# A change to a kernel

A Trainium2 kernel in Tile. Each change is traced through the code before it is run; then its result is given, and at the end why.

## The inputs

From the reference program:

~~~python
D_MODEL = 1024
BATCH = 1
SEQ = 2048
DEPTH = 1
MIX_WIDTH = D_MODEL
FOURIER_WIDTH = MIX_WIDTH // 2
FOURIER_GROUPS = 8
FOURIER_GROUP_DIM = FOURIER_WIDTH // FOURIER_GROUPS
HYENA_WIDTH = MIX_WIDTH - FOURIER_WIDTH
HYENA_ORDER = 2
SHORT_CONV = 3
POS_BANDS = 16
POS_EMB_DIM = 1 + 2 * POS_BANDS
FILTER_HIDDEN = 64
FILTER_INNER_LAYERS = 2
N_DIRECTIONS = 2
IN_WIDTH = FOURIER_WIDTH + (HYENA_ORDER + 1) * HYENA_WIDTH
D_FF = 4 * D_MODEL
DECAY_TARGET = 1e-2
FAST_DECAY_PCT = 0.3
SLOW_DECAY_PCT = 1.5
MAX_DECAY = math.log(DECAY_TARGET) / FAST_DECAY_PCT
MIN_DECAY = math.log(DECAY_TARGET) / SLOW_DECAY_PCT
EPS = 1e-5
kernel_name = 'hybrid_fnet_hyena_parallel_block'
_drawn_inputs = setup_inputs
def setup_inputs(seed: int = 0) -> dict:
    key = jax.random.key(seed)
    ks = jax.random.split(key, 20)
    f32 = jnp.float32
    def nrm(k, shape, scale):
        return jax.random.normal(k, shape, f32) * scale
    def gain(k, shape):
        return 1.0 + 0.02 * jax.random.normal(k, shape, f32)
    return {
        'x': jax.random.normal(ks[0], (BATCH, SEQ, D_MODEL), f32),
        'g_mix': gain(ks[1], (DEPTH, D_MODEL)),
        'w_in': nrm(ks[2], (DEPTH, D_MODEL, IN_WIDTH), D_MODEL ** -0.5),
        'conv_w': nrm(ks[3], (DEPTH, SHORT_CONV, (HYENA_ORDER + 1) * HYENA_WIDTH), SHORT_CONV ** -0.5),
        'conv_b': nrm(ks[4], (DEPTH, (HYENA_ORDER + 1) * HYENA_WIDTH), 0.01),
        'filt_w0': nrm(ks[5], (DEPTH, POS_EMB_DIM, FILTER_HIDDEN), POS_EMB_DIM ** -0.5),
        'filt_b0': nrm(ks[6], (DEPTH, FILTER_HIDDEN), 0.1),
        'filt_w_inner': nrm(ks[7], (DEPTH, FILTER_INNER_LAYERS, FILTER_HIDDEN, FILTER_HIDDEN), FILTER_HIDDEN ** -0.5),
        'filt_b_inner': nrm(ks[8], (DEPTH, FILTER_INNER_LAYERS, FILTER_HIDDEN), 0.1),
        'filt_freq': gain(ks[9], (DEPTH, FILTER_HIDDEN)),
        'filt_w_out': nrm(ks[10], (DEPTH, FILTER_HIDDEN, HYENA_ORDER * N_DIRECTIONS * HYENA_WIDTH), FILTER_HIDDEN ** -0.5),
        'long_d': nrm(ks[11], (DEPTH, HYENA_ORDER, HYENA_WIDTH), 0.1),
        'g_fourier': gain(ks[12], (DEPTH, FOURIER_WIDTH)),
        'g_hyena': gain(ks[13], (DEPTH, HYENA_WIDTH)),
        'w_out': nrm(ks[14], (DEPTH, MIX_WIDTH, D_MODEL), MIX_WIDTH ** -0.5),
        'g_mlp': gain(ks[15], (DEPTH, D_MODEL)),
        'w_fc1': nrm(ks[16], (DEPTH, D_MODEL, D_FF), D_MODEL ** -0.5),
        'w_fc2': nrm(ks[17], (DEPTH, D_FF, D_MODEL), D_FF ** -0.5),
        'g_final': gain(ks[18], (D_MODEL,)),
    }
def setup_inputs(seed=0):
    import zlib
    import numpy as np
    out = dict(_drawn_inputs(seed))
    spreads = {}
    factors = {'g_fourier': 5.386, 'g_hyena': 5.459, 'g_mlp': 3.789, 'g_final': 2.909}
    for name, (base, spread) in spreads.items():
        noise = np.random.default_rng([zlib.crc32(name.encode()), seed]).standard_normal(out[name].shape)
        drawn = base * np.exp(spread * noise) if base else spread * noise
        out[name] = __import__('jax').numpy.asarray(drawn.astype(out[name].dtype))
    for name, factor in factors.items():
        out[name] = (out[name] * factor).astype(out[name].dtype)
    return out
~~~

## The kernel

This version passes the check below. Parts that the changes do not touch are left out, as marked.

~~~python
import math
from contextlib import ExitStack
import numpy as np
import concourse.bass as bass
import concourse.tile as tile
from concourse import mybir
from concourse._compat import with_exitstack
F32 = mybir.dt.float32
FR = mybir.dt.float32r
BF16 = mybir.dt.bfloat16
AF = mybir.ActivationFunctionType
ALU = mybir.AluOpType
EPS = 1e-5
MAX_DECAY = math.log(1e-2) / 0.3
MIN_DECAY = math.log(1e-2) / 1.5
TAU = 2.0 * math.pi
MAGIC = 1.5 * 2.0**23
TAU_PARTS = (6.28125, 0.0019350051879882812, 3.019916e-07)
PI_IN = 3.1415925
def _tables():
    f32, f64 = np.float32, np.float64
    tau = 2.0 * np.pi
    T = {}
# ... lines 24 to 50 left out
    for sp in range(2):
# ... lines 52 to 85 left out
    FF = np.zeros((64, 2, 17, 2, 2, 64), f64)
# ... lines 87 to 91 left out
    R = np.zeros((2, 64, 128), f64)
# ... lines 93 to 102 left out
def _fourier_order():
    order = []
    for b in range(2):
        gs = range(4 * b, 4 * b + 4)
        order += [64 * g + k for g in gs for k in range(1, 32)]
        order += [64 * g + k for c in (gs[:2], gs[2:]) for k in (0, 32) for g in c]
        order += [64 * g + 64 - k for g in gs for k in range(1, 32)]
    return order
P = 128
NT = 16
ORDER = ("m1", "m2", "m6", "m5", "m7", "m3", "m4")
@with_exitstack
def hybrid_block(ctx: ExitStack, tc: tile.TileContext, A, out):
    nc = tc.nc
    DRAM, PSUM = bass.MemoryType.DRAM, bass.MemoryType.PSUM
    dram = ctx.enter_context(tc.tile_pool(name="dram", bufs=1, space=DRAM))
    def scratch(name, shape):
        return dram.tile(shape, F32, tag=name, name=name)
# ... lines 121 to 131 left out
    cpool = ctx.enter_context(tc.tile_pool(name="cpool", bufs=1))
    ps = ctx.enter_context(tc.tile_pool(name="ps", bufs=2, space=PSUM))
    small = ctx.enter_context(tc.tile_pool(name="small", bufs=8))
    def pool(name, side="left"):
        return tc.tile_pool(name=name, bufs=1, side=side, reuse_waits="tile")
    def pa(nm):
        return ps.tile([P, 512], F32, tag="a", name=nm, bufs=8)
    def load(pl, tag, shape, src, bufs=1):
        t = pl.tile(shape, F32, tag=tag, name=tag, bufs=bufs)
        nc.sync.dma_start(t, src)
        return t
    ident = load(cpool, "ident", [P, P], A["ident"])
    gmix = load(cpool, "gmix", [P, 8], A["g_mix"])
    ones = cpool.tile([P, P], F32, tag="ones", name="ones")
    nc.vector.memset(ones, 1.0)
    def split(hi, lo, src, scale=None, eng=None):
        if scale is None:
            nc.scalar.copy(hi, src)
            (eng or nc.vector).tensor_sub(lo, src, hi)
        else:
            nc.scalar.mul(hi, src, scale)
            nc.vector.scalar_tensor_tensor(out=lo, in0=src, scalar=scale, in1=hi, op0=ALU.mult, op1=ALU.subtract)
    def mm3(o, lh, ll, rh, rl, start, stop, more=False):
        nc.tensor.matmul(o, lhsT=lh, rhs=rh, start=start, stop=False, skip_group_check=more)
        nc.tensor.matmul(o, lhsT=lh, rhs=rl, start=False, stop=False, skip_group_check=more)
        nc.tensor.matmul(o, lhsT=ll, rhs=rh, start=False, stop=stop, skip_group_check=more)
    def rsqrt(v, pl, nm, keep=None):
        s, r = (pl.tile(list(v.shape), F32, tag=f"{a}_{nm}", name=f"{a}_{nm}") for a in ("sq", "rc"))
        q = pl.tile(list(v.shape), F32, tag=f"nw_{nm}{keep or ''}", name=f"nw_{nm}", bufs=keep)
# ... lines 161 to 172 left out
    def rms(src, width, junk, nm, keep=None):
        ssq = small.tile([P, 1], F32, tag="ssq", name=f"ssq_{nm}")
        nc.scalar.activation(junk, src, AF.Square, accum_out=ssq)
        v = small.tile([P, 1], F32, tag="var", name=f"v_{nm}")
        nc.vector.tensor_scalar(out=v, in0=ssq, scalar1=1.0 / width, scalar2=EPS, op0=ALU.mult, op1=ALU.add)
        return rsqrt(v, small, "s", keep)
    def transposed(src, nm):
        for b in (0, 4):
            pt = pa(f"pt_{nm}")
            for k in range(4):
                nc.tensor.transpose(pt[:, 128 * k : 128 * k + 128], src[:, 128 * (b + k) : 128 * (b + k) + 128], ident)
            yield b, pt.rearrange("p (k t) -> p k t", k=4)
    x_t = A["x"].rearrange("(p t) d -> p t d", t=NT)
    def fourier_weights(wp):
# ... lines 187 to 189 left out
        for k in range(9):
            if k < 8:
# ... lines 192 to 195 left out
                wt[k] = wp.tile([P, 4, 128], F32, tag="wt", name="wt", bufs=2)
                nc.scalar.copy(wt[k], p.rearrange("p (c d) -> p c d", c=4))
            if k:
# ... lines 199 to 201 left out
                wr = wp.tile([P, 512], F32, tag="wr", name="wr", bufs=2)
# ... lines 203 to 205 left out
    def filter_hidden(fh):
# ... lines 207 to 210 left out
        for half in range(2):
            cur = {}
            for layer in range(3):
                for q in (2 * half, 2 * half + 1):
# ... lines 215 to 218 left out
                    a = fh.tile([P, 512], F32, tag="arg", name="arg", bufs=2)
                    nc.vector.tensor_scalar(out=a, in0=p, scalar1=fb[:, layer : layer + 1], scalar2=fb[:, 3:4], op0=ALU.add, op1=ALU.mult)
                    n = fh.tile([P, 512], F32, tag="turn", name="turn")
# ... lines 222 to 226 left out
                    if layer < 2:
                        cur[q] = fh.tile([P, 512], F32, tag="hid", name="hid", bufs=2)
# ... lines 229 to 231 left out
                    emb = fh.tile([P, 8, P], F32, tag="emb", name="emb", bufs=2)
# ... lines 233 to 239 left out
    def weights_in(wp, sets, stage):
        w = {}
        for h, s in enumerate(sets):
            src = wfd if s < 0 else A["w_in"][:, (1536, 512, 1024)[s] : (1536, 512, 1024)[s] + 512]
            for k in range(8):
                hi, lo = (wp.tile([P, 512], FR, tag=f"{n}{h}{k}", name=f"{n}{h}{k}") for n in ("wh", "wl"))
                pl, tag, bufs = stage[(8 * h + k) % len(stage)]
                if tag != "xt":
                    t = pl.tile([P, 512], F32, tag=tag, name="st", bufs=bufs)
                    nc.sync.dma_start(t, src[128 * k : 128 * k + 128, :])
                elif k % 2 == 0:
                    two = pl.tile([P, 2, 512], F32, tag=tag, name="st2", bufs=bufs)
# ... lines 252 to 261 left out
    def project(ip, fx, cps, sets, uf):
# ... lines 263 to 265 left out
        def fetch(i):
            if uf is None and i < NT:
                t = order[i]
                xts[t] = fx.tile([P, 1024], F32, tag="xt", name="xt", bufs=2)
                for c in (slice(0, 512), slice(512, 1024)) if i == 0 else (slice(0, 1024),):
                    nc.sync.dma_start(xts[t][:, c], x_t[:, t, c])
        def norm(t, xt):
            junk = xt if t == 15 else ip.tile([P, 1024], BF16, tag="junk", name="junk")
            rx[t] = rms(xt, 1024, junk, "x", NT)
        def front(t):
            xh = ip.tile([P, 8, P], FR, tag="xh", name="xh", bufs=2)
            xl = ip.tile([P, 8, P], FR, tag="xl", name="xl", bufs=2)
            xc = ip.tile([P, 8, P], F32, tag="xc", name="xc", bufs=2)
# ... lines 279 to 290 left out
        def convolve(t, h, s, p, r):
            cp, cw = cps[h], cws[s]
            def term(j, tag, bufs):
                m = cp.tile([P, 512], F32, tag=f"{tag}_{h}", name=tag, bufs=bufs)
                nc.vector.scalar_tensor_tensor(out=m, in0=p, scalar=r, in1=cw[:, j, :], op0=ALU.mult, op1=ALU.mult)
                return m
            def neighbour(j, d):
                full = cp.tile([P, 512], F32, tag=f"m2_{h}", name="full")
                nc.scalar.mul(full, p, r)
                m = cp.tile([P, 512], F32, tag=f"nb{j}_{h}", name="nb")
# ... lines 301 to 309 left out
            def finish(acc, m, tt):
                nc.vector.tensor_add(acc, acc, m)
                nc.sync.dma_start(gd[s][:, tt, :], acc)
# ... lines 313 to 335 left out
        after = [[i + 1] if h == 0 and i < 15 else [] for i, h in parts]
        if uf is not None:
            after[1:3] = [], [2]
        for at, (i, h) in enumerate(parts):
# ... lines 340 to 366 left out
            if at % 2:
                yield
    def turned(dst, c, src):
        nc.vector.transpose(dst.rearrange("p c f e -> p c e f")[:, 8 * c : 8 * c + 8], src)
    def fourier(fp, uf, e1f, ffs):
        groups = [(0,)] + [(f, f + 1) for f in range(1, 17, 2)]
        G = fp.tile([P, 128, 32, 2], F32, tag="Gf", name="Gf")
# ... lines 374 to 379 left out
        def rows(i):
            n, p = len(groups[i]), pa("pf2")
            neg = fp.tile([P, 2, P], F32, tag="neg", name="neg", bufs=2)[:, 0:n]
# ... lines 383 to 398 left out
            sb = fp.tile([P, 2, 2, 62], F32, tag="sb", name="sb", bufs=2)[:, 0:n]
            nc.scalar.copy(sb, v[:, :, 132:256].rearrange("p s (c j) -> p s c j", c=2))
            row = fp.tile([P, 2, 388], F32, tag="row", name="row", bufs=2)[:, 0:n]
            def part(c, w):
                return row[:, :, c : c + 2 * w].rearrange("p s (c j) -> p s c j", c=2)
# ... lines 404 to 412 left out
    def filters(ctx, tp, fx, fp, gp, zp, zzs, norms, emb, wo, e1k, f2, dk8, tabs):
        e1h, e1l = (fp.tile([P, P], FR, tag=n, name=n) for n in ("e1h", "e1l"))
        split(e1h, e1l, e1k)
        longd = fp.tile([P, 8], F32, tag="longd", name="longd")
# ... lines 417 to 419 left out
        class Unit:
            def __init__(self, ct, n):
                self.ct, self.n = ct, n
            def generate(self, q):
                if q == 0:
                    i = units.index(self)
                    if i in (1, 4):
                        k = zp.tile([P, 2, 8, 32, 16], FR, tag="zz", name="k")
                        self.k = [k[:, j] for j in range(2)]
                    else:
                        self.k = [(sp if i in (2, 5, 7) else fp).tile([P, 8, 32, 16], FR, tag=n, name=n) for n in ("kh", "kl")]
                    self.acc = fp.tile([P, 4, 128], F32, tag="acc", name="acc", bufs=2)
# ... lines 432 to 438 left out
                for i in range(4):
                    nc.tensor.matmul(
                        p[:, 128 * i : 128 * i + 128], lhsT=emb[:, 4 * q + i, :], rhs=wo[:, self.n, 128 * self.ct : 128 * self.ct + 128], start=True, stop=True
                    )
                k4 = fp.tile([P, 4, 128], F32, tag="kt", name="kt", bufs=2)
                nc.vector.tensor_mul(k4, p.rearrange("p (l c) -> p l c", l=4), dec)
                if q == 0:
                    self.k0 = fp.tile([1, 128], F32, tag="k0", name="k0", bufs=2)
                    nc.vector.tensor_copy(self.k0, k4[0:1, 0, :])
                hi, lo = (t.rearrange("p c l j -> p l c j")[:, 4 * q : 4 * q + 4] for t in self.k)
                split(hi, lo, k4.rearrange("p l (c j) -> p l c j", c=8), None, nc.gpsimd if q % 2 and self is not units[7] else nc.vector)
                if q == 0:
                    nc.scalar.square(self.acc, k4)
                else:
                    sq = fp.tile([P, 4, 128], F32, tag="sqr", name="sqr", bufs=2)
# ... lines 454 to 458 left out
            def normalise(self):
                i = units.index(self)
                p = pa("psum_k")
                nc.tensor.matmul(p[:, 0:1], lhsT=self.acc[:, 0, :], rhs=ones[:, 0:1], start=True, stop=True)
                v = fp.tile([P, 1], F32, tag="vk", name="vk", bufs=2)
                nc.vector.tensor_scalar(out=v, in0=p[:, 0:1], scalar1=EPS, scalar2=None, op0=ALU.add)
                self.sc = rsqrt(v, fp, "k", 8)
                self.dk = fp.tile([P, 1], F32, tag="dk", name="dk", bufs=2)
                nc.vector.tensor_scalar(out=self.dk, in0=v, scalar1=self.sc, scalar2=longd[:, i : i + 1], op0=ALU.mult, op1=ALU.mult)
                if self.n:
                    both = fp.tile([P, 1], F32, tag="both", name="both", bufs=2)
                    nc.vector.tensor_scalar(out=both, in0=self.sc, scalar1=units[i - 4].sc, scalar2=None, op0=ALU.mult)
                    self.diag = fp.tile([P, 128], F32, tag="diag", name="diag")
                    nc.scalar.mul(self.diag, ident, both)
            def skip(self):
                p = pa("pdk")[0:1, 0:128]
                nc.tensor.matmul(p, lhsT=self.dk, rhs=ident, start=True, stop=False)
                nc.tensor.matmul(p, lhsT=ones[0:1, 0:1], rhs=self.k0, start=False, stop=True)
                hi, lo = (t[0:1, :, 0, :] for t in self.k)
                k0 = p.rearrange("p (c j) -> p c j", c=8)
                nc.scalar.copy(hi, k0)
                nc.vector.tensor_sub(lo, k0, hi)
                if self.n:
                    p = pa("pdiag")
                    nc.tensor.matmul(p[:, 0:128], lhsT=ones, rhs=self.diag, start=True, stop=True)
                    nc.scalar.copy(norms[:, self.ct], p[:, 0:128])
            def scale(self, q, eng):
                z = zzs[0][:, 4 * q : 4 * q + 4, 128 * self.ct : 128 * self.ct + 128]
                eng.tensor_mul(z, z, norms[:, self.ct : self.ct + 1, :].broadcast_to([P, 4, 128]))
            def stage1(self, c):
                if c == 0 and self is units[7]:
                    self.G = fp.tile([P, 64, 32, 2], F32, tag="kh", name="Gk")
                elif c == 0:
                    self.G = gp.tile([P, 64, 32, 2], F32, tag="Gk", name="Gk")
                p = pa("pk1")
                mm3(p, e1h, e1l, self.k[0][:, c], self.k[1][:, c], True, True)
                turned(self.G, c, p.rearrange("p (l c e) -> p c e l", c=8, e=2))
            def stage2(self, q):
                p = pa("pk2")
                for j in range(4):
                    nc.tensor.matmul(p[:, 128 * j : 128 * j + 128], lhsT=f2[:, 4 * q + j, :], rhs=self.G[:, :, 4 * q + j], start=True, stop=True)
                if q % 2 == 0:
                    self.ks = sp.tile([P, 8, 128], F32, tag="ks", name="ks", bufs=3)
                nc.scalar.copy(self.ks[:, 4 * (q % 2) : 4 * (q % 2) + 4, :], p.rearrange("p (f c) -> p f c", f=4))
                if q % 2:
                    dst = kd[self.ct][self.n].rearrange("h p s x -> (p s) h x")[:, :, 512 * q - 512 : 512 * q + 512]
                    nc.sync.dma_start(dst, self.ks.rearrange("p (h f) c -> p h (f c)", h=1).broadcast_to([P, 2, 1024]))
        units = [Unit(ct, n) for n in range(2) for ct in range(4)]
        decs = {}
        def decay(k):
            if k < 32:
                u, q = units[k // 4], 8 * (k % 4)
                pl, tag = (fx, "xt") if k >= 8 and k % 2 else (fp, "dec")
                decs[k] = pl.tile([P, 8, 128], F32, tag=tag, name="dec", bufs=2)
                nc.sync.dma_start(decs[k], A["decay"][u.ct][:, q : q + 8, :])
        for u in units[:2]:
            for q in range(8):
# ... lines 516 to 520 left out
                yield
        sp = ctx.enter_context(pool("spectra", "right"))
        GENERATE = [(3, 5, 7, 7, 9, 11, 13, 15)] * 5 + [(7, 8, 9, 10, 11, 12, 13, 15)]
        LOAD = {(5, 0): 0, (5, 8): 1, (6, 0): 2, (6, 8): 3}
        SCALE = {(6, 5): 0, (6, 6): 1, (6, 8): 2, (6, 9): 3, (6, 10): 4, (6, 11): 5, (7, 10): 6, (7, 12): 7}
        LAST = ((), (), (), (), (), (0, 1, 2), (3, 4, 5), (6, 7))
        for i, u in enumerate(units):
            new = units[i + 1] if i < 7 else None
            def others(step):
# ... lines 530 to 533 left out
                if (i, step) == (6, 5):
                    tabs.append(tp.tile([P, 32, P], F32, tag="emb", name="f2h"))
                    for f in range(0, 32, 8):
                        nc.sync.dma_start(tabs[0][:, f : f + 8], A["f2"][:, f : f + 8])
                if (i, step) in LOAD:
                    cs = slice(128 * LOAD[i, step], 128 * LOAD[i, step] + 128)
                    if not zzs:
                        zzs.append(zp.tile([P, NT, 512], F32, tag="zz", name="zz"))
# ... lines 542 to 561 left out
    def hyena(hp, wp, rp, zz, e1, b1, f2, a2, work):
        def big(nm):
            return (rp if nm == "W" else wp).tile([P, 64, 32, 2], F32, tag=nm, name=nm, bufs=1 if nm == "W" else 2)
        class Block:
            def __init__(self, n, ct):
                self.n, self.ct = n, ct
                self.cs = slice(128 * ct, 128 * ct + 128)
                self.y, self.ahead = {}, {}
            def load(self):
                self.xg = hp.tile([P, NT, 128], F32, tag="xg", name="xg", bufs=2)
                nc.sync.dma_start(self.xg, gd[1 + self.n][:, :, self.cs])
            def spectrum(self, q):
                if self is blocks[7] and q > 3:
                    if q == 4:
                        self.room = rp.tile([P, 4, 2, 4, 128], F32, tag="W", name="ks4")
                    ks = self.room[:, q - 4]
                else:
                    ks = hp.tile([P, 2, 4, 128], F32, tag="ks", name="ks", bufs=4)
                src = kd[self.ct][self.n].rearrange("h p s x -> (h p) s x")[:, :, 512 * q : 512 * q + 512]
                nc.sync.dma_start(ks.rearrange("p s f c -> p s (f c)"), src)
                if q == 0:
                    nc.scalar.copy(ks[64:65, 0, 0, :], ks[64:65, 1, 0, :])
                    for h in (0, 64):
                        nc.gpsimd.memset(ks[h : h + 1, 1, 0, :], 0.0)
                return ks
            def first(self, c):
                if c == 0:
                    self.G = big("G")
                p = pa("pz1")
                lo = 128 * self.ct + 16 * c
                for sp in range(2):
                    nc.tensor.matmul(p[:, 256 * sp : 256 * sp + 256], lhsT=e1[:, sp, :], rhs=zz[:, :, lo : lo + 16], start=True, stop=True)
                turned(self.G, c, p.rearrange("p (l c e) -> p c e l", c=8, e=2))
            def second(self, q):
                ks = self.ahead.pop(q) if q in self.ahead else self.spectrum(q)
                p = pa("pz2")
                for j in range(4):
                    nc.tensor.matmul(p[:, 128 * j : 128 * j + 128], lhsT=f2[:, 4 * q + j, :], rhs=self.G[:, :, 4 * q + j], start=True, stop=True)
                p3 = p.rearrange("p (f c) -> p f c", f=4)
                zs = hp.tile([P, 4, 128], F32, tag="zs", name="zs", bufs=4)
                nc.scalar.mul(zs[0:64], p3[64:128], -1.0)
                nc.scalar.copy(zs[64:128], p3[0:64])
                y = hp.tile([P, 4, 128], F32, tag="y", name="y", bufs=5)
                nc.vector.tensor_mul(y, p3, ks[:, 0])
                nc.gpsimd.tensor_mul(zs, zs, ks[:, 1])
                (nc.gpsimd if q in ((0, 1) if self is blocks[7] else (0, 1, 2, 3)) else nc.vector).tensor_add(y, y, zs)
                self.y[q] = y
            def inverse(self, q):
                if q == 0:
                    self.V = big("V")
                p = pa("pv")
                for j in range(4):
                    nc.tensor.matmul(p[:, 128 * j : 128 * j + 128], lhsT=a2[:, 4 * q + j, :], rhs=self.y[q][:, j, :], start=True, stop=True)
                nc.scalar.copy(self.V[:, :, 4 * q : 4 * q + 4].rearrange("p c f e -> p f c e"), p.rearrange("p (f c e) -> p f c e", f=4, e=2))
            def turn(self, c):
                if c == 0:
                    self.W = big("G" if self is blocks[6] else "W")
                turned(self.W, c, self.V.rearrange("p c f e -> p c e f")[:, 8 * c : 8 * c + 8])
            def gate(self, q):
                p = pa("pb")
                for sp in range(2):
                    h = slice(64 * sp, 64 * sp + 64)
                    rows = self.W[:, :, 16 * sp + 4 * q : 16 * sp + 4 * q + 4].rearrange("p c l e -> p l c e")
                    nc.tensor.matmul(p[h], lhsT=b1[:, h], rhs=rows, start=True, stop=True)
                nc.vector.tensor_mul(
                    zz[:, 4 * q : 4 * q + 4, self.cs], p.rearrange("p (t c) -> p t c", t=4), self.xg[:, 4 * q : 4 * q + 4, :]
                )
        LAG = 3
        TURNS = ((0,), (1,), (2, 3), (4, 5), (6, 7))
        LAST = ((0,), (1, 2), (3, 4), (5, 6), (7,))
        FIRSTS = ((0, 1), (2, 3), (4,), (5,), (6,), (7,), (), ())
        blocks = [Block(n, ct) for n in range(2) for ct in range(4)]
        for k in range(4):
            blocks[0].ahead[k] = blocks[0].spectrum(k)
            nc.sync.dma_start(a2[:, 8 * k : 8 * k + 8], A["a2"][:, 8 * k : 8 * k + 8])
        for c in range(8):
            blocks[0].first(c)
        for i in range(8):
            cur, old, older, new = (blocks[j] if 0 <= j < 8 else None for j in (i, i - 1, i - 2, i + 1))
            for q in range(8):
                if new and q == 7:
                    new.ahead[0] = new.spectrum(0)
                cur.second(q)
                if older and q == 1:
                    for k in range(4):
                        older.gate(k)
# ... lines 648 to 669 left out
                if new:
                    for c in FIRSTS[q]:
                        new.first(c)
        old, older = blocks[7], blocks[6]
        for q in range(8 - LAG, 8):
            old.inverse(q)
# ... lines 676 to 692 left out
    class Out:
        def __init__(self, wp, zp, zz, gy):
            self.wp, self.zp, self.zz, self.gy, self.w, self.begun = wp, zp, zz, gy, [], {}
            self.raw, self.r = {}, {}
        def load(self, hp, k):
            self.raw[k] = hp.tile([P, 2, 4, 128], F32, tag="ks", name="ost", bufs=4).rearrange("p s f c -> p (s f c)")
            nc.sync.dma_start(self.raw[k], A["w_out"][128 * k : 128 * k + 128, :])
        def weights(self, hp, k):
            if k not in self.raw:
                self.load(hp, k)
            if k % 2 == 0:
                n = "GVGV"[k // 2]
                self.pair = self.wp.tile([P, 32, 128], F32, tag=n, name=n, bufs=2).bitcast(FR).rearrange("p (n f) c -> p n (f c)", n=4)
            hi, lo = (self.pair[:, 2 * (k % 2) + j, :] for j in range(2))
            split(hi, lo, self.raw[k], self.gy[:, k : k + 1])
            self.w.append((hi, lo))
        def fourier_rows(self, t, pl, tag, bufs, late=None):
            yf = pl.tile([P, 4, P], F32, tag=tag, name="yf", bufs=bufs)
            if late is not None:
                nc.scalar.copy(yf[:, 0, 0:1], late)
            src = yfd.rearrange("(b q) f c -> q f b c", b=2)
            dst = yf.rearrange("p (b n) c -> p b (n c)", b=2)
            nc.sync.dma_start(dst[0:64], src[:, t, :, 0:256])
            nc.sync.dma_start(dst[64:128], src[:, 16 - t, :, 132:388] if t else src[:, 16, :, 0:256])
            return yf.rearrange("p n c -> p (n c)")
        def parts(self, yn, yh, yl, t=0):
            pt = pa("pt_y")
            for k in range(4):
                nc.tensor.transpose(pt[:, 128 * k : 128 * k + 128], yn[:, 128 * k : 128 * k + 128], turn if t else ident)
            split(yh, yl, pt.rearrange("p (k t) -> p k t", k=4))
            return yh, yl
        def norms(self, hp):
            for t in tokens[0:2]:
                junk = hp.tile([P, 512], BF16, tag="yjunk", name="yjunk")
                self.r[t] = rms(self.zz[:, t, :], 512, junk, "h")
        def multiply(self, p, parts, g, h):
            cols = slice(512 * h, 512 * h + 512)
            for k in range(4):
                w = self.w[4 * g + k]
                mm3(p, parts[0][:, k, :], parts[1][:, k, :], w[0][:, cols], w[1][:, cols], g == 0 and k == 0, g == 1 and k == 3)
        def ahead(self, hp, late):
# ... lines 734 to 737 left out
            for y in rows:
                junk = hp.tile([P, 512], BF16, tag="yjunk", name="yjunk")
                nc.scalar.mul(y, y, rms(y, 512, junk, "f"))
            yield
            for t, yn in zip(tokens, rows):
                fronts.append(self.parts(yn, *(hp.tile([P, 4, P], F32, tag="y", name=n, bufs=5).bitcast(FR) for n in ("yh", "yl")), t))
            yield
            for t, f in zip(tokens, fronts):
                self.begun[t] = [pa("po") for _ in range(2)]
                for h in range(2):
                    self.multiply(self.begun[t][h], f, 0, h)
                yield
    tokens = [8 * blk + j + 4 * h for blk in range(2) for j in range(4) for h in range(2)]
    def project_out(op, work, rp, b):
        quarter = [P, 4, P]
        for tag, shape, dt, bufs in (
# ... lines 754 to 760 left out
            ("es1", quarter, F32, 1),
            *((f"ea{h}{n}", quarter, FR, 1) for n in ("m1", "m2") for h in "hl"),
            ("oyn", [P, 512], F32, 2),
            ("oyf", quarter, F32, 2),
# ... lines 765 to 767 left out
        ):
            op.tile(shape, dt, tag=tag, name=tag, bufs=bufs)
        def front(t):
            r = []
            for g in range(2):
                if g == 0 and t in work.begun:
                    r.append(None)
                    continue
                y = work.zz[:, t, :] if g else work.fourier_rows(t, op, "oyf", 2)
                yn = op.tile([P, 512], F32, tag="oyn", name="oyn", bufs=2)
                yh, yl = (op.tile([P, 4, P], FR, tag=n, name=n, bufs=4) for n in ("oyh", "oyl"))
                nc.scalar.mul(yn, y, work.r[t] if g and t in work.r else rms(y, 512, yn, "fh"[g]))
                r.append(work.parts(yn, yh, yl, 0 if g else t))
            return r
        def back(t, f, z):
            xt = op.tile([P, 1024], F32, tag="oxt", name="oxt", bufs=2)
            nc.sync.dma_start(xt, x_t[:, t, :])
            x2 = op.tile([P, 1024], F32, tag="ox2", name="ox2", bufs=2)
# ... lines 786 to 796 left out
        def rows_up(x2, wait=()):
            hm = op.tile([P, 1024], F32, tag="hm", name="hm")
            r = rms(x2, 1024, hm, "m")
            nc.vector.scalar_tensor_tensor(out=hm, in0=x2, scalar=r, in1=gml, op0=ALU.mult, op1=ALU.mult)
            for t in wait:
                nc.scalar.copy(t[:, 0:4:2, 0:1], hm[:, 0:2].rearrange("p (k f) -> p k f", k=2))
            dst = op.tile([P, 8, P], F32, tag="raw", name="raw", bufs=3)
            for b, pt in transposed(hm, "m"):
                nc.scalar.copy(dst[:, b : b + 4], pt)
            return dst
        def combine(blk, j, left, right):
            b11, b21, b12, b22 = left[:, 0:4], left[:, 4:8], right[:, 0:4], right[:, 4:8]
            t1, t2, t3, t4 = (op.tile([P, 4, P], F32, tag="tb", name=n, bufs=4) for n in ("t1", "t2", "t3", "t4"))
            eng = nc.vector if 4 * blk + j == 7 else nc.gpsimd
            eng.tensor_sub(t1, b12, b11)
            eng.tensor_sub(t2, b22, t1)
            eng.tensor_sub(t3, b22, b12)
            eng.tensor_sub(t4, b21, t2)
            for n, src in {"m1": b11, "m2": b21, "m3": b22, "m4": t4, "m5": t1, "m6": t2, "m7": t3}.items():
                nc.sync.dma_start(bd[blk][n][:, :, 128 * j : 128 * j + 128], src)
        fronts, old, left = [front(t) for t in tokens[0:3]], None, None
        early = {}
        for i in range(NT + 1):
            if i == 11:
                wa, wb = fc1_weights(rp, 0, 0, old[:, 0:1])
                a11, a12 = wa[:, 0:4], wa[:, 4:8]
                sums = [op.tile([P, 4, P], F32, tag=f"es{j}", name=f"es{j}") for j in range(2)] + [a11, a12]
                for n, src in (("m1", a11), ("m2", a12), ("m5", sums[0]), ("m6", sums[1])):
                    if n == "m5":
                        fc1_sums(nc.gpsimd, wa, wb, sums)
                    early[n] = [op.tile([P, 4, P], FR, tag=f"ea{h}{n}", name=f"ea{h}{n}") for h in "hl"]
                    split(*early[n], src, None, nc.gpsimd)
            if i == 15:
                zf = work.zp.tile([P, NT, 512], FR, tag="zz", name="zf")
                for n, j in (("m1", 0), ("m2", 8)):
                    b[n] = zf[:, j : j + 4], zf[:, j + 4 : j + 8]
                    fc1_tokens(b, 0, n)
            if i < NT:
                x2 = back(tokens[i], *fronts.pop(0))
            else:
                begun = [pa("p1u"), pa("p1m")]
                for p, n in zip(begun, ("m1", "m2")):
                    fc1_product(p, early[n], b[n], True)
                following = fc1_weights(rp, 1, 1)
                ahead = {}
                for n, tag, src in (("m1", "oyn", following[0][:, 0:4]), ("m2", "oyf", following[0][:, 4:8])):
                    ahead[n] = [op.tile([P, 4, P], FR, tag=tag, name=f"eb{h}{n}", bufs=2) for h in "hl"]
                    split(*ahead[n], src)
                for n, tag in (("m5", "G"), ("m6", "V"), ("m3", "G"), ("m7", "V")):
                    t = work.wp.tile([P, 32, 128], F32, tag=tag, name=f"b{n}", bufs=2).bitcast(FR).rearrange("p (n f) c -> p n (f c)", n=8)
# ... lines 847 to 851 left out
            if i == 1:
                gml = load(op, "gml", [P, 1024], A["g_mlp"].broadcast_to([P, 1024]))
            if old is not None:
                up = rows_up(old, [b[n][0] for n in ("m5", "m6", "m7")] if i == NT else ())
                if i % 2:
                    left = up
                else:
                    with tc.high_priority(offset=450 if i == NT else 0):
                        combine(*divmod((i - 1) // 2, 4), left, up)
            old = x2
        with tc.high_priority(offset=500):
            for n in ("m5", "m6"):
                fc1_split(b, n)
        begun += [pa(f"p1{n}") for n in "vum"]
        for p, n in zip(begun[3:], ("m1", "m2")):
            fc1_product(p, ahead[n], b[n], True)
        fc1_product(begun[2], early["m5"], b["m5"], True)
        m1, c = (t.rearrange("p k f -> p (k f)") for t in sums[0:2])
        nc.scalar.copy(m1, begun[0])
        fc1_activate(c, begun[1], m1, nc.scalar, 0, "m1")
        fc1_product(begun[0], early["m6"], b["m6"], False)
        return (wa, wb), following, begun
    w1v = A["w_fc1"].rearrange("(k p) f -> p k f", p=P)
    def fc1_weights(rp, f, pair, late=None):
        r = []
        for j, i in enumerate((f, f + 16)):
            t = rp[:, 2 * pair + j, :].rearrange("p (k f) -> p k f", k=8)
            if late is not None:
                nc.scalar.copy(t[:, 0, 0:1], late)
            nc.sync.dma_start(t, w1v[:, :, 128 * i : 128 * i + 128])
            r.append(t)
        return r
    def fc1_load(b, blk, n):
        nc.sync.dma_start(b[n][1].bitcast(F32), bd[blk][n])
    def fc1_split(b, n, eng=None):
        hi, lo = b[n]
        for k in (slice(0, 2), slice(2, 4)):
            split(hi[:, k], lo[:, k], lo[:, k].bitcast(F32), None, eng)
    def fc1_tokens(b, blk, n):
        fc1_load(b, blk, n)
        fc1_split(b, n)
    def fc1_product(p, a, b, start):
        for k in range(4):
            mm3(p, a[0][:, k, :], a[1][:, k, :], b[0][:, k, :], b[1][:, k, :], start and k == 0, k == 3, not start)
    def fc1_sums(eng, wa, wb, s):
        a11, a12, a21, a22 = wa[:, 0:4], wa[:, 4:8], wb[:, 0:4], wb[:, 4:8]
        eng.tensor_add(s[0], a21, a22)
        eng.tensor_sub(s[1], s[0], a11)
        eng.tensor_sub(s[2], a11, a21)
        eng.tensor_sub(s[3], a12, s[1])
    def fc1_activate(c, p, other, queue, f, n):
# ... lines 903 to 906 left out
        if f < 31:
            if other is not None:
                nc.scalar.activation(c, c, AF.Relu)
            nc.scalar.square(c, c)
# ... lines 911 to 914 left out
    def fc1_store(c, queue, f, n):
        blk, f = divmod(f, 16)
        queue.dma_start(ad[blk][n][f], c)
    w2v = A["w_fc2"].rearrange("(f p) d -> p f d", p=P)
    left, right = slice(0, 512), slice(512, 1024)
    def fc2_rows(blk, n, g):
        f, f2 = slice(2 * g, 2 * g + 2), slice(2 * g + 16, 2 * g + 18)
        b = {
            "m1": w2v[:, f, left],
            "m2": w2v[:, f2, left],
            "m3": w2v[:, f2, right],
            "m4": td[:, f, 2],
            "m5": td[:, f, 0],
            "m6": td[:, f, 3],
            "m7": td[:, f, 1],
        }
        return ad[blk][n][f].rearrange("f p t -> p f t"), b[n]
    def fc2_product(p, j, a, b, start):
        tk = slice(128 * j, 128 * j + 128)
        for g in range(2):
            mm3(p, a[0][:, g, tk], a[1][:, g, tk], b[0][:, g, :], b[1][:, g, :], start and g == 0, g == 1, not start)
    def fc1(mp, rp, zp, b, first, following, begun):
        def weights(wa, wb, step):
            a = {}
            a11, a12, a22 = wa[:, 0:4], wa[:, 4:8], wb[:, 4:8]
            def put(n, src, eng=None):
                a[n] = [mp.tile([P, 4, P], FR, tag=f"a{h}", name=f"a{h}{n}", bufs=9) for h in "hl"]
                split(*a[n], src, None, eng)
            if step == 0:
                s = None, None, a11, a12
            else:
                if step > 1:
                    put("m1", a11)
                    put("m2", a12, nc.gpsimd)
                s = [mp.tile([P, 4, P], F32, tag="sa", name=f"s{j}", bufs=4) for j in range(4)]
                fc1_sums(nc.gpsimd, wa, wb, s)
                put("m6", s[1])
                put("m5", s[0], nc.gpsimd)
            put("m7", s[2])
            put("m3", s[3], nc.gpsimd)
            put("m4", a22, nc.gpsimd)
            return a
        def keep(p, nm):
            t = mp.tile([P, 512], F32, tag="keep", name=nm, bufs=4)
            nc.scalar.copy(t, p)
            return t
        def activate(f, half, h, p, other):
            c = mp.tile([P, 512], F32, tag="c", name="c", bufs=11)
            n = {(0, 0): "m1", (1, 0): "m2", (1, 1): "m4"}.get((half, h))
            fc1_activate(c, p, other, nc.sync if f < 30 else nc.scalar, f, n)
            acts[f, half, h] = c
        def sums(f):
            a11, a12, a21, a22 = (acts.pop((f, *k)) for k in ((0, 0), (1, 0), (0, 1), (1, 1)))
            s1, s2, s4 = (mp.tile([P, 512], F32, tag="c", name=n, bufs=11) for n in ("s1", "s2", "s4"))
            nc.vector.tensor_add(s1, a21, a22)
            nc.vector.tensor_sub(s2, s1, a11)
            nc.vector.tensor_sub(a21, a11, a21)
            nc.vector.tensor_sub(s4, a12, s2)
            for n, t in (("m6", s2), ("m5", s1), ("m3", s4), ("m7", a21)):
                fc1_store(t, nc.sync if f < 30 else nc.scalar, f, n)
        acts = {}
        mp.tile([P, 512], F32, tag="c", name="c", bufs=11)
        mp.tile([P, 512], F32, tag="keep", name="keep", bufs=4)
        for h in "hl":
            mp.tile([P, 4, P], FR, tag=f"a{h}", name=f"a{h}", bufs=9)
        mp.tile([P, 4, P], F32, tag="sa", name="sa", bufs=4)
        b["m4"] = [mp.tile([P, 4, 512], FR, tag=f"b{h}m4", name=f"b{h}m4") for h in "hl"]
        with tc.high_priority(offset=700):
            fc1_load(b, 0, "m4")
            old, nxt = None, weights(*first, 0)
        with tc.high_priority(offset=200):
            for n in ("m7", "m4", "m3"):
                fc1_split(b, n)
        acts[0, 0, 0] = mp.tile([P, 512], F32, tag="c", name="c0", bufs=11)
        nc.sync.dma_start(acts[0, 0, 0], ad[0]["m1"][0])
        for i in range(33):
            def use(p, a, n, start, step):
                if n in a:
                    fc1_product(p, a[n], b[n], start)
                if step == 15:
                    fc1_tokens(b, 1, n)
            if i < 32:
                a = nxt
                if i < 31:
                    nxt = weights(*(fc1_weights(rp, (i + 1) % 16, 1 - i % 2) if i else following), i + 1)
                pu, pm = (pa("p1u"), pa("p1m")) if i > 1 else begun[3 * i : 3 * i + 2]
                use(pu, a, "m1", True, i)
                if i:
                    m1 = keep(pu, "km1")
            if old:
                use(old["u"], old["a"], "m4", False, i - 1)
                activate(i - 1, 1, 0, old["u"], None)
            if i < 32:
                use(pm, a, "m2", True, i)
                if i:
                    activate(i, 0, 0, pm, m1)
            if old:
                use(old["v"], old["a"], "m3", False, i - 1)
                activate(i - 1, 0, 1, old["v"], old["u2"])
                sums(i - 1)
            if i < 32:
                use(pu, a, "m6", False, i)
                with tc.high_priority(offset=400 if i in (0, 15, 16, 17) else 0):
                    u2 = keep(pu, "ku2")
                pv = pa("p1v") if i else begun[2]
                use(pv, a, "m5", True, i)
                use(pu, a, "m7", False, i)
                u3 = keep(pu, "ku3")
                activate(i, 1, 1, pv, u3)
                old = {"u": pu, "v": pv, "a": a, "u2": u2}
        zf = zp.tile([P, 8, 2, 512], FR, tag="zz", name="zf")
        fc2_begun = {}
        for i, n in enumerate(("m1", "m2")):
            parts = []
            for j, v in enumerate(fc2_rows(0, n, 0)):
                t = rp[:, 2 * i + j, :].rearrange("p (f c) -> p f c", f=2)
                nc.sync.dma_start(t, v)
                parts.append((zf[:, 4 * i + 2 * j], zf[:, 4 * i + 2 * j + 1]))
                split(*parts[j], t)
            fc2_begun[n] = [pa("p2" + "um"[i]) for _ in range(4)]
            for j, p in enumerate(fc2_begun[n]):
                fc2_product(p, j, *parts, True)
        return fc2_begun
    def fc2(mp, blk, gfin, begun):
        out_t = out.rearrange("(p t) d -> p t d", t=NT)
        todo = {
            "m1": ("u", True, (0, 0)),
            "m2": ("m", True, (0, 0)),
            "m6": ("u", False, (0, 1)),
            "m5": ("v", True, (1, 1)),
            "m3": ("v", False, (0, 1)),
            "m7": ("u", False, (1, 1)),
# ... lines 1047 to 1049 left out
        if begun:
            steps = [(0, n, e) for e in range(2) for n in ("m1", "m2")] + steps[4:]
        held, raws, parts, acc = {}, {}, {}, {}
        def fetch(k):
            if k < len(steps) and not (begun and k < 2):
                g, n, e = steps[k]
                raws[k] = [load(mp, tag, [P, 2, 512], v, bufs) for (tag, bufs), v in zip((("ra", 10), ("rb", 11)), fc2_rows(blk, n, 2 * g + e))]
        def prepare(k):
            if k in raws:
                parts[k] = []
                for side, t in zip("ab", raws.pop(k)):
                    hl = [mp.tile([P, 2, 512], FR, tag="q", name=f"q{side}{h}{steps[k][1]}", bufs=16) for h in "hl"]
                    split(*hl, t)
                    parts[k].append(hl)
        def residual(t0):
            for t in range(t0, t0 + 4):
                acc[t] = load(mp, "acc", [P, 1024], x2d[:, 8 * blk + t, :], 12)
        junk = mp.tile([P, 1024], BF16, tag="mjunk", name="mjunk")
        def finish(i):
            t = acc[i]
            r = rms(t, 1024, junk, "o")
            nc.vector.scalar_tensor_tensor(out=t, in0=t, scalar=r, in1=gfin, op0=ALU.mult, op1=ALU.mult)
            nc.sync.dma_start(out_t[:, 8 * blk + i, :], t)
        ssq = {}
        def squares(i, c):
            s = small.tile([P, 1], F32, tag="ssq", name="ssq_l")
            nc.scalar.activation(junk[:, c], acc[i][:, c], AF.Square, accum_out=s)
            nc.gpsimd.tensor_mul(acc[i][:, c], acc[i][:, c], gfin[:, c])
            return s
        def finish_last(i):
            s, v = squares(i, left), small.tile([P, 1], F32, tag="var", name="v_l")
            nc.vector.tensor_add(s, s, ssq[i])
            nc.vector.tensor_scalar(out=v, in0=s, scalar1=1.0 / 1024, scalar2=EPS, op0=ALU.mult, op1=ALU.add)
            r = rsqrt(v, small, "s")
            for c, queue in ((right, nc.scalar), (left, nc.sync)):
                t = acc[i][:, c]
                if queue is nc.scalar:
                    nc.scalar.mul(t, t, r)
                else:
                    nc.vector.tensor_scalar(out=t, in0=t, scalar1=r, scalar2=None, op0=ALU.mult)
                queue.dma_start(out_t[:, 8 * blk + i, c], t)
        def use(k, j):
            g, n, e = steps[k]
            bank, start, (rows, cols) = todo[n]
            if k in parts:
                if start and e == 0:
                    held[bank, j] = pa(f"p2{bank}")
                fc2_product(held[bank, j], j, *parts[k], start and e == 0)
            else:
                held[bank, j] = begun[n][j]
            if e == 0:
                return
            i = j + 4 * rows
            t = acc[i][:, 512 * cols : 512 * cols + 512]
            nc.vector.tensor_add(t, t, held[bank, j])
            if g == 3 and blk == 1 and i in (6, 7):
                if n == "m7":
                    ssq[i] = squares(i, right)
                elif n == "m4":
                    finish_last(i)
            elif g == 3 and n in ("m3", "m4"):
                finish(i)
        AHEAD = 8
        with tc.high_priority(offset=300):
            for k in range(5 if begun else 4):
                fetch(k)
# ... lines 1116 to 1136 left out
    def run(*steps):
        live = list(steps)
        while live:
            live = [g for g in live if next(g, live) is not live]
    fxs = ctx.enter_context(ExitStack())
    fx = fxs.enter_context(pool("fx"))
    with pool("ip") as ip, pool("cp1") as cp1:
        with pool("cp0", "right") as cp0:
            run(project(ip, fx, (cp0, cp1), (1, 2), None), filter_hidden(cp0), fourier_weights(cp0))
        zstack, tabs, early = (ctx.enter_context(ExitStack()) for _ in range(3))
        zp = zstack.enter_context(pool("zp", "right"))
        uf = zp.tile([P, NT, 512], F32, tag="zz", name="uf")
# ... lines 1149 to 1152 left out
        def second_weights(room, tiles):
            rows = A["w_fc2"].rearrange("(h f p) d -> p h f d", h=2, p=P)
            room = room.rearrange("p f c -> p (f c)").rearrange("p (n h d) -> p n h d", n=2, h=2)
            for f, tile_f in enumerate(tiles):
                t = room[:, f % 2]
                nc.scalar.copy(t[:, 0, 0:1], uf[:, tile_f, 0:1])
                nc.sync.dma_start(t, rows[:, :, f, :])
                b11, b12, b21, b22 = (t[:, h, 512 * e : 512 * e + 512] for h in range(2) for e in range(2))
# ... lines 1161 to 1166 left out
        def tables():
# ... lines 1168 to 1171 left out
            got.append(cpool.tile([8, 128], F32, tag="dk8", name="dk8"))
            for n in range(2):
                nc.sync.dma_start(got[-1][4 * n : 4 * n + 4, :], A["long_d"].rearrange("a (c n) j -> n (a c) j", n=2)[n])
            f2, emb = (pl.tile([P, 32, P], F32, tag=n, name=n) for pl, n in ((tp, "f2"), (tp, "emb")))
# ... lines 1176 to 1185 left out
            for f in (1, 5, 9, 11, 13, 15):
# ... lines 1187 to 1191 left out
                t = fx.tile([P, n, 2, P], F32, tag="xt" if n > 2 else "st", name="ff", bufs=6 - n)
# ... lines 1193 to 1200 left out
    norms = early.enter_context(pool("norms", "right")).tile([P, 4, 128], F32, tag="norms", name="norms")
# ... lines 1202 to 1214 left out
    zz, = zzs
    b1 = load(tabs.enter_context(pool("tabs2", "right")), "b1", [P, P], A["b1"])
    with pool("raws") as rp:
        with pool("wts") as wp:
# ... lines 1219 to 1222 left out
            raws = rp.tile([P, 32, 128], F32, tag="W", name="W").rearrange("p (n f) c -> p n (f c)", n=4)
# ... lines 1224 to 1229 left out
    with pool("fc2") as mp:
        mp.tile([P, 2, 512], F32, tag="ra", name="ra", bufs=10)
        mp.tile([P, 2, 512], F32, tag="rb", name="rb", bufs=11)
        mp.tile([P, 2, 512], FR, tag="q", name="q", bufs=16)
        mp.tile([P, 1024], BF16, tag="mjunk", name="mjunk")
        mp.tile([P, 1024], F32, tag="gfin", name="gfin")
        mp.tile([P, 1024], F32, tag="acc", name="acc", bufs=12)
# ... lines 1237 to 1239 left out
def kernel(**inputs):
# ... lines 1241 to 1268 left out
    for name, a in arrays.items():
        a = np.ascontiguousarray(a)
        feed[f"in_{name}"] = a
        A[name] = nc.dram_tensor(f"in_{name}", a.shape, mybir.dt.from_np(a.dtype), kind="ExternalInput").ap()
    out = nc.dram_tensor("out_0", (2048, 1024), F32, kind="ExternalOutput").ap()
# ... lines 1274 to 1278 left out
~~~

## The check

Each version is built for the chip and then run in the instruction-level simulator with its race detector on. The run must end, and the outputs must be finite and agree with the reference within bounds. A version can fail by a data race, a semaphore race, a deadlock, NaN or inf, wrong values, a read of memory that it has not written, or a refusal by the build. The simulator fills memory that was never written with NaN and refuses most reads of bytes that still belong to an earlier tile. Tile gives a tile its slot at its first write; tiles of one tag take their slots in the order in which the code first writes them, while other ready work may be reordered; a deadlock over slots is found when the kernel is built. The race detector takes semaphore waits and drains, with what follows from them, as order. Queue order serves between TensorE's matmuls and transposes, except in the row-tile case below; on another engine it does not order a compute instruction's write after an earlier compute instruction's read, whatever the distance. It also counts as data races, when nothing orders them, two engines on one PSUM bank and 32-partition quadrant, reads included; two matmuls from different row tiles of one tiling mode into one bank and quadrant; and two Pool instructions in which different Q7 cores both read or both write the same 16 partitions, the cores being counted from each operand's start partition. A wait on an engine's compute instruction covers its earlier compute instructions. Most reads of SBUF or PSUM bytes last written under another tensor's name are refused, padding included.

## Change 1, to the kernel above

~~~diff
--- before.py
+++ after.py
@@ -584,14 +584,20 @@
                     for h in (0, 64):
                         nc.gpsimd.memset(ks[h : h + 1, 1, 0, :], 0.0)
                 return ks
-            def first(self, c):
-                if c == 0:
-                    self.G = big("G")
-                p = pa("pz1")
-                lo = 128 * self.ct + 16 * c
-                for sp in range(2):
-                    nc.tensor.matmul(p[:, 256 * sp : 256 * sp + 256], lhsT=e1[:, sp, :], rhs=zz[:, :, lo : lo + 16], start=True, stop=True)
-                turned(self.G, c, p.rearrange("p (l c e) -> p c e l", c=8, e=2))
+            def first(self, s):
+                if s == 0:
+                    self.G, self.z1 = big("G"), {}
+                for sp, c in ((0, s), (1, s - 1)):
+                    if not 0 <= c < 8:
+                        continue
+                    p = pa("pz1") if sp == 0 else self.z1[c]
+                    h, lo = slice(64 * sp, 64 * sp + 64), 128 * self.ct + 16 * c
+                    nc.tensor.matmul(p[:, 256 * sp : 256 * sp + 256], lhsT=e1[h, sp, :], rhs=zz[h, :, lo : lo + 16], start=True, stop=True)
+                    if sp == 0:
+                        self.z1[c] = p
+                        nc.scalar.copy(small.tile([P, 1], F32, tag="ssq", name="z1"), p[:, 0:1])
+                if s:
+                    turned(self.G, s - 1, self.z1.pop(s - 1).rearrange("p (l c e) -> p c e l", c=8, e=2))
             def second(self, q):
                 ks = self.ahead.pop(q) if q in self.ahead else self.spectrum(q)
                 p = pa("pz2")
@@ -629,13 +635,13 @@
         LAG = 3
         TURNS = ((0,), (1,), (2, 3), (4, 5), (6, 7))
         LAST = ((0,), (1, 2), (3, 4), (5, 6), (7,))
-        FIRSTS = ((0, 1), (2, 3), (4,), (5,), (6,), (7,), (), ())
+        FIRSTS = ((0, 1), (2, 3), (4,), (5,), (6,), (7,), (8,), ())
         blocks = [Block(n, ct) for n in range(2) for ct in range(4)]
         for k in range(4):
             blocks[0].ahead[k] = blocks[0].spectrum(k)
             nc.sync.dma_start(a2[:, 8 * k : 8 * k + 8], A["a2"][:, 8 * k : 8 * k + 8])
-        for c in range(8):
-            blocks[0].first(c)
+        for s in range(9):
+            blocks[0].first(s)
         for i in range(8):
             cur, old, older, new = (blocks[j] if 0 <= j < 8 else None for j in (i, i - 1, i - 2, i + 1))
             for q in range(8):
@@ -954,9 +960,10 @@
             put("m3", s[3], nc.gpsimd)
             put("m4", a22, nc.gpsimd)
             return a
-        def keep(p, nm):
+        def keep(p, nm, i):
             t = mp.tile([P, 512], F32, tag="keep", name=nm, bufs=4)
-            nc.scalar.copy(t, p)
+            with tc.high_priority(offset=400 if i in (0, 15, 16, 17) else 0):
+                nc.scalar.copy(t, p)
             return t
         def activate(f, half, h, p, other):
             c = mp.tile([P, 512], F32, tag="c", name="c", bufs=11)
@@ -1000,7 +1007,7 @@
                 pu, pm = (pa("p1u"), pa("p1m")) if i > 1 else begun[3 * i : 3 * i + 2]
                 use(pu, a, "m1", True, i)
                 if i:
-                    m1 = keep(pu, "km1")
+                    m1 = keep(pu, "km1", i)
             if old:
                 use(old["u"], old["a"], "m4", False, i - 1)
                 activate(i - 1, 1, 0, old["u"], None)
@@ -1014,12 +1021,11 @@
                 sums(i - 1)
             if i < 32:
                 use(pu, a, "m6", False, i)
-                with tc.high_priority(offset=400 if i in (0, 15, 16, 17) else 0):
-                    u2 = keep(pu, "ku2")
+                u2 = keep(pu, "ku2", i)
                 pv = pa("p1v") if i else begun[2]
                 use(pv, a, "m5", True, i)
                 use(pu, a, "m7", False, i)
-                u3 = keep(pu, "ku3")
+                u3 = keep(pu, "ku3", i)
                 activate(i, 1, 1, pv, u3)
                 old = {"u": pu, "v": pv, "a": a, "u2": u2}
         zf = zp.tile([P, 8, 2, 512], FR, tag="zz", name="zf")
~~~

### Trace

**Step 1. The hunks.**
- `first`: takes step `s` = 0..8. Half `sp=0` of chunk `s` and half `sp=1` of chunk `s-1` are issued together. The operands become `e1[h, sp, :]` and `zz[h, :, lo:lo+16]`, with K = 64 partitions from 0 or from 64. The PSUM tile `pz1` (tag "a", 8 bufs) is held in `self.z1` across steps. A new ScalarE copy reads `p[:, 0:1]` into a `small` tile of tag "ssq". `turned` runs one step late.
- `FIRSTS`: `q=6` gains `(8,)`. The prologue runs `range(9)`.
- `keep`: takes `i` and wraps its copy in `high_priority`. This touches tag "keep" (4 bufs).
- Two call-site hunks: `km1`, `ku2` and `ku3` pass `i`, and the outer priority block goes.

**Step 2. Loop of `first`, by hand (ct = 0).**
- s=0: A0 writes P0[:, 0:256] from partitions 0–63 with `lo`=0. The copy reads P0[:, 0:1]. The pair (1, -1) is skipped, and there is no `turned`.
- s=1: A1 writes P1[:, 0:256] with `lo`=16, and the copy reads P1. B0 writes P0[:, 256:512] from partitions 64–127 with `lo`=0. Then `turned(G, 0, P0)`.
- s=4: A4 goes to P4, B3 to P3 with `lo`=48, then `turned(G, 3, P3)`.
- s=8: (0, 8) is skipped. B7 goes to P7 with `lo`=112, then `turned(G, 7, P7)`.

Chunks 0..7 each get both halves and one transpose, and `z1` ends empty. `FIRSTS` lists 0 to 8 once each, in order, finishing at q=6. That is before the next block's `second(0)` reads `self.G`.

**Step 3. Are the new matmul operands legal?** `lhsT` is [64, 128] and `rhs` is [64, 16, 16], so N = 256 and the output is [128, 256] fp32, half a bank. Both operands start at the same partition, 0 or 64. The Trainium skill, "TensorE: Matmul & The Clock Gate", asks that the row position match the operands' start partition at 0/32/64/96. Both cases meet that.

**Step 4. Do two row tiles write one bank unordered?** A_c (rows 0–63) and B_c (rows 64–127) now come from different row tiles. They write the same tile, so the same bank and all four quadrants. The Trainium skill, "PSUM — Partial Sum Buffer", says software must synchronise such writes. The check does not accept queue order across row tiles.

The new line `nc.scalar.copy(small.tile(...), p[:, 0:1])` is traced between them:
- The copy reads a column that A_c wrote, so it waits on A_c's completion.
- B_c writes columns 256:512 of the same tile after that ScalarE read. Tile serialises any two engines on one bank within a tensor, so B_c waits on the copy.

The chain A_c → copy → B_c consists of semaphore waits, and the copy covers all 128 partitions. The race closes on that line.

**Step 5. Adjacent row tiles on other banks, and slot reuse.** A_s and B_{s-1} may overlap, but they write P_s and P_{s-1}, two live tiles in different banks.

On reuse, the last writer of P_c is B_c. `turned` reads all 512 columns and waits on B_c. The tile's release depends on all accessors, so the next TensorE write into that bank follows a wait on VectorE. In the other direction, A_c's first write waits for the release of the earlier occupant, which follows that occupant's PSUM reader.

**Step 6. ScalarE against VectorE on P_c.** The copy and `turned` both read P_c, and reads count as conflicts. `turned` waits on B_c, which waited on the copy, so they are ordered.

**Step 7. Written-bits.** B_c has `start=True`, which clears the bank's bits but not its data. Columns 0:256 keep A_c's result. No matmul accumulates into P_c. All 512 columns are written under `pz1` before `turned` reads them.

**Step 8. Values.** The old sum ran over all 128 partitions of `e1[:, sp, :]`. The new one keeps only partitions 64·sp to 64·sp+63. The two agree only if `e1[p, sp, :]` is zero outside that half. The lines of `_tables` that build `e1` are left out.

The printed lines give context only:
- Both old matmuls used the same `rhs`, and their outputs are laid side by side as `l` = 16·sp + t, giving 32 values.
- Tokens are `(p t)` with t = 16, so 2048 tokens = 2 halves × 64 partitions × 16.
- The inverse, `gate`, maps `l` = 16·sp + 4q.. to partitions `slice(64*sp, 64*sp+64)` and t = 4q...

Under that same mapping, `l` = 16·sp + t draws only on partition half `sp`, which is the slice the change takes. This fits a table that is zero outside its half but does not prove it.

**Step 9. PSUM slots.** One `pz1` tile now stays live between steps, for example P4 from q=2 to q=3, while `second`, `inverse` and `gate` allocate on tag "a".

With `FIRSTS`, between P_c's first write and its last reader come about one `pz2`, one `pv` and P_{c+1}. The four `pb` tiles arise at q=1, giving P1, pz2, 4 × pb, a possible pv and P2: eight tiles. Each `pb`, `pz2` and `pv` is freed by a reader traced before B1, so no slot needs P1's release first. P7 spans q=5 to q=6 only.

`ahead` holds `begun` tiles, two per token. Its placement (lines 648–669, 676–692) is left out. `first` does not run for i=7 or afterwards, and `ahead` needs the `w_out` weights, so the printed lines show no overlap.

**Step 10. The scratch tile.** Tag "ssq" in `small` has 8 bufs of [P, 1] fp32, the same shape as before, so no space is added. `z1` is written once and never read, so its release follows its own write. An `rms` tile of that tag is released by the `tensor_scalar` traced right after it. The ScalarE neighbours (`zs` copies, the `V` copy) touch other tiles.

**Step 11. `keep` priority.** For i in (0, 15, 16, 17), `km1` and `ku3` now also get offset 400; `km1` is skipped at i=0. The data edges are unchanged:
- `km1` reads `pu` after m1, and m6 waits on it.
- `ku2` precedes m7.
- `ku3` precedes the next trip's m4.

The tag is first written in code order: km1, ku2, ku3 per trip. `ku2` of trip 15 is last read in trip 16 by `activate(i - 1, 0, 1, old["v"], old["u2"])`. By then the later tiles are ku3(15) and km1(16). The fourth tile after it is ku3(16), traced after that read. Four slots suffice, and priority only moves ready work.

**Step 12. Weighing.** No printed line leads to a certain fault. The riskiest new access is B_c's write into the bank that A_c wrote from another row tile. It is closed by the ScalarE copy of `p[:, 0:1]`, through Tile's same-bank serialisation. The remaining risks, in order, are a race if that edge is not drawn for disjoint columns, wrong values if `e1` is not zero outside its half, and slot pressure from omitted lines. The forecast is a pass.

Verdict before the run: it passes the check (chance of passing: 73 in 100).

### Result

The version passed the check. It also gave the right result on a Trainium2 chip.

## Why change 1 passed

A near version failed with a data race:

~~~text
PsumBankConflict: PSUM bank conflict (core 0): PE WRITE(pz1_5735) and the earlier PE WRITE(pz1_5735) both use PSUM bank 0, partitions 0-31, and nothing orders them: the earlier instruction is PE instruction #2554 and engine PE is only synchronized with PE instructions through #2529. PSUM collision: two Tensor Engine matmuls from different row tiles (stationary operands at SBUF partitions 0 and 64, tiling mode 64x128) write the same PSUM bank quadrant (partitions 0-127 and 0-127) without ordering. The PE array runs different row tiles of one tiling mode concurrently; on trn2 this is NRT error 1004 (PSUM_COLLISION) at 4 or more fp32 columns per matmul and silently wrong sums at 1-2 columns.
[cut]
~~~

From that version to this one:

~~~diff
--- before.py
+++ after.py
@@ -591,18 +591,12 @@
                     if not 0 <= c < 8:
                         continue
-                    p = pa("pz1") if sp == 0 else self.z1[c][0]
+                    p = pa("pz1") if sp == 0 else self.z1[c]
                     h, lo = slice(64 * sp, 64 * sp + 64), 128 * self.ct + 16 * c
-                    m = nc.tensor.matmul(p[:, 256 * sp : 256 * sp + 256], lhsT=e1[h, sp, :], rhs=zz[h, :, lo : lo + 16], start=True, stop=True)
+                    nc.tensor.matmul(p[:, 256 * sp : 256 * sp + 256], lhsT=e1[h, sp, :], rhs=zz[h, :, lo : lo + 16], start=True, stop=True)
                     if sp == 0:
-                        self.z1[c] = p, m
-                    else:
-                        tc.add_manual_dep(
-                            m.ins,
-                            self.z1[c][1].ins.name,
-                            mybir.DependencyInfo(mybir.DependencyClass.Sync, mybir.DependencyReason.ANTI),
-                            reason="halves of the partitions into one bank",
-                        )
+                        self.z1[c] = p
+                        nc.scalar.copy(small.tile([P, 1], F32, tag="ssq", name="z1"), p[:, 0:1])
                 if s:
-                    turned(self.G, s - 1, self.z1.pop(s - 1)[0].rearrange("p (l c e) -> p c e l", c=8, e=2))
+                    turned(self.G, s - 1, self.z1.pop(s - 1).rearrange("p (l c e) -> p c e l", c=8, e=2))
             def second(self, q):
                 ks = self.ahead.pop(q) if q in self.ahead else self.spectrum(q)
~~~

The weak place is the pair of matmuls in `first` that fill one `pz1` tile. With `h = slice(64 * sp, 64 * sp + 64)` their operands start at partitions 0 and 64, two row tiles, and each writes 256 fp32 columns of one bank on all 128 partitions. The original contracted over all 128 partitions, one row tile, where queue order sufficed.

The rule is in the Trainium skill, "PSUM — Partial Sum Buffer": different row tiles must not write one bank at once, and software must order them. The message agrees, including error 1004 from 4 columns up.

The near version relied on `tc.add_manual_dep` between the two matmuls. Its message names two PE writes of `pz1_5735`, from partitions 0 and 64: the earlier is #2554, and PE is synchronized only through #2529. The edge therefore left no wait covering that write. The message does not say why; likely an edge between two TensorE instructions became queue order only.

`nc.scalar.copy(small.tile([P, 1], F32, tag="ssq", name="z1"), p[:, 0:1])` routes the order through ScalarE. It waits on the `sp == 0` matmul, and the `sp == 1` matmul, on the same bank and all four quadrants, must wait on it. The chip run was right; no chip run of the near version is shown.

The trace in hindsight. Step 4 decided it: the row-tile pair, closed by the chain through the ScalarE copy. The counts hold: N = 16 × 16 = 256, eight PSUM tiles around q=1 (1+1+4+1+1), and `ku3` of trip 16 as the fourth `keep` tile after `ku2` of trip 15.

Step 8 rested on the left-out `_tables`; right values in the simulator and on the chip settle that the half-partition contraction loses nothing that matters. Step 9 rested on left-out lines of `hyena` and `ahead`; the build found no slot deadlock. The clean race check settles that the second matmul is ordered after the first although the copy reads other columns.

To carry over. When a change cuts a matmul's contraction into partition halves that write one bank of one PSUM tile, trace a chain of semaphore waits, or an explicit drain, from the first row tile's matmul to the second. A read of that bank by another engine between them gave one here; a manual dependency between the two matmuls did not.
